# Hybrid recurrent, convolution and memory-attention block followed by product-key expert layer

A Trainium2 kernel in raw Bass, and a series of changes to it. Each change is traced through the code, then its result is given.

The first phase projects prompt and sample tokens in three column blocks on the tensor engine. The scalar engine evacuates PSUM, and the vector engine runs the convolutions, the recurrence scan and the normalizations, followed by attention over memory. The expert phase loops over token tiles and heads: the vector engine picks the top sixteen keys per head, `pool` gathers the chosen rows into the eight `ring` buffers through the index halves `ibuf[0]` and `ibuf[1]`, and dot products, Gelu and diagonal matmuls accumulate the output. Counting semaphores such as `evac_done`, `idx_ready`, `gath`, `diags` and `used` order the engines. `Chain` waits order dependent instructions within the vector engine.

## The inputs

The reference program's inputs, by name, type and shape:

~~~text
x_prompt: float32 [1, 1024, 1024]
x_sample: float32 [8, 8, 1024]
mem_prompt: float32 [1, 256, 1024]
cache_mem_k: float32 [1, 8, 256, 4, 64]
cache_mem_v: float32 [1, 8, 256, 4, 64]
state_lru_conv: float32 [1, 8, 3, 512]
state_lru_h: float32 [1, 8, 512]
state_sc_conv: float32 [1, 8, 2, 256]
w_in: float32 [1, 1024, 2048]
lru_conv_w: float32 [1, 4, 512]
lru_conv_b: float32 [1, 512]
w_rg_a: float32 [1, 8, 64, 64]
b_rg_a: float32 [1, 512]
w_rg_x: float32 [1, 8, 64, 64]
b_rg_x: float32 [1, 512]
lru_lambda: float32 [1, 512]
sc_conv_w: float32 [1, 3, 256]
w_mem_kv: float32 [1, 1024, 512]
g_lru: float32 [1, 512]
g_sc: float32 [1, 256]
g_mem: float32 [1, 256]
w_out: float32 [1, 1024, 1024]
ln1_g: float32 [1, 1024]
ln1_b: float32 [1, 1024]
peer_wq: float32 [1, 1024, 2048]
peer_keys: float32 [1, 8, 2, 128, 128]
peer_u: float32 [1, 16384, 1024]
peer_v: float32 [1, 16384, 1024]
ln2_g: float32 [1, 1024]
ln2_b: float32 [1, 1024]
~~~

## The kernel

This version passes the check below. Parts that the changes do not touch are left out, as marked.

~~~python
import numpy as np
import concourse.bass as bass
from concourse import mybir
F32 = mybir.dt.float32
U32 = mybir.dt.uint32
ALU = mybir.AluOpType
ACT = mybir.ActivationFunctionType
AX = mybir.AxisListType
P = 128
D = 1024
KD = D // P
SEQ, SB, SS = 1024, 8, 8
NS = SB * SS
NT = SEQ + NS
NTD = NT + NS
BLOCKS = [(0, 512), (512, 512), (1024, 64)]
D_LRU, D_SC, D_MEM = 512, 256, 256
CL, CS, CM = D_LRU // P, D_SC // P, D_MEM // P
HD, MH, NM = 64, 4, 256
MC = NM // P
LRU_CONV, SC_CONV = 4, 3
PH, DK, NK, TOPK = 8, 128, 128, 16
SIDES = 2 * PH
SLOTS = PH * TOPK
TILES = SEQ // P
GRP = TOPK
RING = 8
DIAGS = 4
ALPHA = 2.0 ** 0.25
LN_EPS, RMS_EPS = 1e-5, 1e-6
LRU_C = 8.0
LOW = -3.0e38
PARAMS = [("conv_w", LRU_CONV * CL), ("conv_b", CL), ("b_a", CL), ("b_x", CL), ("lam", CL),
          ("sc_w", SC_CONV * CS), ("g", CL + CS + CM), ("h0", CL * SB)]
PCOL, NPAR = {}, 0
for _n, _w in PARAMS:
    PCOL[_n] = NPAR
    NPAR += _w
STATES = [("conv_p", CL * 3), ("h_p", CL), ("sc_p", CS * 2), ("conv_s", CL * SB * 3), ("h_s", CL * SB),
          ("sc_s", CS * SB * 2)]
SCOL, NST = {}, 0
for _n, _w in STATES:
    SCOL[_n] = NST
    NST += _w
class Carver:
    def __init__(self, arena, at):
        self.arena, self.at = arena, at
    def take(self, cols):
        a = self.arena[:, self.at:self.at + cols]
        self.at += cols
        return a
class Chain:
    def __init__(self, eng, sem):
        self.eng, self.sem, self.n = eng, sem, 0
    def did(self, ins):
        ins.then_inc(self.sem, 1)
        self.n += 1
        return self.n
    def wait(self):
        self.eng.wait_ge(self.sem, self.n)
    def link(self, ins):
        self.did(ins)
        self.wait()
    def restart(self):
        self.eng.sem_clear(self.sem)
        self.n = 0
def build(nc, A, O):
    ctx = []
    def sem(name):
        s = nc.semaphore(name)
        ctx.append(s)
        return s.__enter__()
    def sb(name, shape, dt=F32):
        t = nc.sbuf_tensor(name, shape, dt)
        ctx.append(t)
        return t.__enter__()
    ARENA = 50432
    arena_t = sb("arena", [P, ARENA])
    arena = arena_t[:, :]
    w = Carver(arena, 0)
    xT = w.take(KD * NT).rearrange("p (k t) -> p k t", k=KD)
    win = [w.take(KD * P).rearrange("p (k m) -> p k m", k=KD) for _ in range(4)]
    qT = w.take(CM * NT).rearrange("p (c t) -> p c t", c=CM)
    kT = w.take(CM * NM).rearrange("p (c m) -> p c m", c=CM)
    w = Carver(arena, 0)
    wq = w.take(SIDES * KD * DK)
    r = Carver(arena, w.at)
    yT = r.take((CL + CS + CM) * NTD).rearrange("p (c t) -> p c t", t=NTD)
    m = Carver(arena, r.at)
    w_out = r.take(KD * D).rearrange("p (k n) -> p k n", k=KD)
    memT = m.take(KD * NM).rearrange("p (k t) -> p k t", k=KD)
    wkv = m.take(KD * 2 * D_MEM).rearrange("p (k n) -> p k n", k=KD)
    ring = [arena[:, w.at + i * 2 * D:w.at + (i + 1) * 2 * D] for i in range(RING)]
    b = Carver(arena, r.at)
    kvp = b.take(MC * 2 * D_MEM)
    kv_v = kvp.rearrange("p (m n) -> p m n", m=MC)
    wrg = b.take(CL * 2 * P)
    wrg_v = wrg.rearrange("p (c g m) -> p c g m", c=CL, g=2)
    rmsb = b.take(NT)
    a = Carver(arena, b.at)
    rb, ib, db, ab, qb, sq = (b.take(NT) for _ in range(6))
    xl = b.take(3 + SEQ + SB * (3 + SS))
    xc = [b.take(NT) for _ in range(2)]
    gg = [b.take(NT) for _ in range(2)]
    scx = b.take(NT)
    scb, scc = xc[0], gg[0]
    cx = xl[:, 0:2 + SEQ + SB * (2 + SS)]
    ckT = a.take(SB * CM * NM).rearrange("p (b c m) -> p b c m", b=SB, c=CM)
    cv = a.take(SB * MC * D_MEM).rearrange("p (b c n) -> p b c n", b=SB, c=MC)
    prob = [a.take(MH * NM) for _ in range(2)]
    probT = [a.take(MH * NM) for _ in range(2)]
# ... lines 112 to 137 left out
    st = sb("st", [P, NST])
    scst = sb("scst", [P, CS * SB * 2])
    cvst = sb("cvst", [P, CL * SB * 3])
    zero = sb("zero", [P, P])
    small = sb("small", [P, 64])
# ... lines 143 to 152 left out
    eu = sb("eu", [P, TOPK], U32)
    idx_w = sb("idx_w", [P, 2 * SLOTS], U32)
    sc_n = sb("sc_n", [P, SLOTS])
    ga_c = sb("ga_c", [P, SLOTS])
    ex = sb("ex", [P, SLOTS])
    den = sb("den", [P, 2 * PH])
    ibuf = [sb(f"ibuf{i}", [P, RING], U32) for i in range(2)]
    gbuf = sb("gbuf", [P, GRP])
    acts = sb("acts", [P, GRP])
    gel = sb("gel", [P, GRP])
    pt = nc.psum_tensor("ps", [P, 8 * 512], F32)
    ctx.append(pt)
# ... lines 165 to 187 left out
    w_staged, w_used, qt_mm, qt_cp, sk_mm, sk_used = (sem("w_staged"), sem("w_used"), sem("qt_mm"), sem("qt_cp"),
                                                      sem("sk_mm"), sem("sk_used"))
    g_exp_in, g_exp, idx_ready = sem("g_exp_in"), sem("g_exp"), sem("idx_ready")
    gath = [sem(f"gath{i}") for i in range(RING)]
    dots, gelus, diags, used, y_mm, y_free, x1c_free, x1c_ready = (
        sem("dots"), sem("gelus"), sem("diags"), sem("used"), sem("y_mm"), sem("y_free"), sem("x1c_free"),
        sem("x1c_ready"))
    yo_ready, yo_free, v2_done, sd2_done = sem("yo_ready"), sem("yo_free"), sem("v2_done"), sem("sd2_done")
    def pcol(name, i):
        return par[:, PCOL[name] + i:PCOL[name] + i + 1]
    UNITS = [("lru", i, [i, CL + i]) for i in range(CL)] + \
            [("sc", i, [2 * CL + i, 2 * CL + CS + i, 2 * CL + 2 * CS + i]) for i in range(CS)] + \
            [("q", 0, [2 * CL + 3 * CS, 2 * CL + 3 * CS + 1])]
    MORDER = [mm for _, _, ms in UNITS for mm in ms]
    JOB0 = [3 * sum(len(x[2]) for x in UNITS[:k]) for k in range(len(UNITS) + 1)]
    NU = len(UNITS)
    AT = TILES + 1
    NL = TILES + 1
    def seg(buf, halo):
        return buf[:, 0:halo + SEQ], buf[:, halo + SEQ:].rearrange("p (s t) -> p s t", s=SB)
    xlp, xls = seg(xl, 3)
    cxp, cxs = seg(cx, 2)
    def tok(buf):
        return buf[:, 0:SEQ], buf[:, SEQ:NT].rearrange("p (s t) -> p s t", s=SB)
    block = nc.Block()
    ctx.append(block)
    block = block.__enter__()
    @block.sync
    def _(sp):
        def load(name, dst, src):
            sp.dma_start(dst, src).then_inc(ld[name] if isinstance(name, str) else name, 16)
        load("consts", consts[:, :], A["consts"])
        load("par", par[:, :], A["par"])
        load("memT", memT, A["memT"])
        load("wkv", wkv, A["wkv"])
        for i in range(4):
            load(ld_win[i], win[i], A["w_in"][MORDER[i]])
            if i < 3:
                t0, tn = BLOCKS[i]
                load(ld_xT[i], xT[:, :, t0:t0 + tn], A["xT"][:, :, t0:t0 + tn])
        load("cvst", cvst[:, :], A["cvst"])
# ... lines 229 to 261 left out
        def x1T_of(row):
            return O["x1T"][bass.ds(row, P), :].rearrange("p (k t) -> p k t", k=KD)
# ... lines 264 to 267 left out
        with sp.Fori(0, TILES) as tau:
# ... lines 269 to 272 left out
            sp.wait_ge(yo_ready, tau + 1)
            sp.dma_start(O["y"][bass.ds(tau * P, P), :], yout).then_inc(st_y, 16)
            sp.wait_ge(st_y, 16 * (tau + 1))
            sp.nop().then_inc(yo_free, 1)
# ... lines 277 to 280 left out
    def _(pool):
        def turn(turn_no):
            first = turn_no * GRP
            for half in range(2):
                pool.wait_ge(idx_ready, 2 * turn_no + half + 1)
                pool.sem_inc(turned, 1)
                for i in range(RING):
                    s = half * RING + i
                    pool.wait_ge(used, first + s + 1)
                    pool.sem_inc(turned, 1)
                    pool.indirect_dma_start(
                        out=ring[i], out_offset=None, in_=A["uv"],
                        in_offset=bass.IndirectOffsetOnAxis(ap=ibuf[half][:, i:i + 1], axis=0)).then_inc(gath[i], 16)
        with pool.Fori(0, TILES) as tau:
            with pool.Fori(0, PH) as h:
# ... lines 296 to 299 left out
    def _(pe):
# ... lines 301 to 314 left out
        def project(k):
            job = JOB0[k]
            for mm_ in UNITS[k][2]:
                i = MORDER.index(mm_)
                pe.wait_ge(ld_win[i % 4], 16 * (i // 4 + 1))
                for bi, (t0, tn) in enumerate(BLOCKS):
                    if i == 0:
                        pe.wait_ge(ld_xT[bi], 16)
                    if job >= 3:
                        pe.wait_ge(evac_done, job - 2)
# ... lines 325 to 329 left out
        def gates(c_):
            if c_ == 0:
                pe.wait_ge(ld["wrg"], 16)
            pe.wait_ge(conv_done, c_ + 1)
            for bi, (t0, tn) in enumerate(BLOCKS):
                for g in range(2):
                    job = (c_ * 3 + bi) * 2 + g
                    if job >= 2:
                        pe.wait_ge(gate_ev, job - 1)
                    mm(bank[3 + g][:, 0:tn], wrg_v[:, c_, g, :], xc[c_ % 2][:, t0:t0 + tn], start=True, stop=True)\
                        .then_inc(gate_mm, 1)
        def sumsq(k, first, last_, group):
            pe.wait_ge(sq_done, k + 1)
            if first and group:
                pe.wait_ge(rms_root, group)
            for bi, (t0, tn) in enumerate(BLOCKS):
                l_ = mm(bank[5 + bi][:, 0:tn], ones, sq[:, t0:t0 + tn], start=first, stop=last_)
            l_.then_inc(rms_mm, 1)
# ... lines 348 to 354 left out
        def transposes(t, heads):
            pe.wait_ge(s_norm, t + 1)
            if t >= 1:
                pe.wait_ge(t_copied, t)
            for j in range(heads * MC):
                last = nc.tensor.transpose(ps[:, 1024 + j * P:1024 + (j + 1) * P], prob[t % 2][:, j * P:(j + 1) * P],
                                           ident)
            last.then_inc(t_mm, 1)
        def scores(t):
            if t == 0:
                pe.wait_ge(evac_done, JOB0[NU])
            if t >= 1:
                pe.wait_ge(s_exp, t)
            for h in range(MH):
                lo = HD * (h % 2)
                j = (h % 2) * 2 + h // 2
                last = mm(ps[:, j * NM:(j + 1) * NM], qT[lo:lo + HD, h // 2, t * P:(t + 1) * P],
                          kT[lo:lo + HD, h // 2, :], start=True, stop=True)
            last.then_inc(s_mm, 1)
        def values(t):
            pe.wait_ge(t_copied, t + 1)
            if t >= 1:
                pe.wait_ge(ym_done, t)
            pv = probT[t % 2].rearrange("p (h c t) -> p h c t", h=MH, c=MC)
            for h in range(MH):
                lo = HD * (h % 2)
                for c_ in range(MC):
                    last = mm(bank[4][lo:lo + HD, (h // 2) * P:(h // 2) * P + P],
                              kv_v[:, c_, D_MEM + h * HD:D_MEM + (h + 1) * HD], pv[:, (h % 2) * 2 + h // 2, c_, :],
                              start=c_ == 0, stop=c_ == MC - 1)
            last.then_inc(pv_mm, 1)
# ... lines 386 to 393 left out
        pe.wait_ge(ld["ckT"], 16)
        sT = [bank[g][:, 0:NM].rearrange("p (c h b t) -> p c h b t", c=MC, h=2, b=SB) for g in range(2)]
        for c_ in range(MC):
            for h in range(MH):
                lo = HD * (h % 2)
                for b_ in range(SB):
                    q0 = SEQ + b_ * SS
                    last = mm(sT[h % 2][:, c_, h // 2, b_, :], ckT[lo:lo + HD, b_, h // 2, c_ * P:(c_ + 1) * P],
                              qT[lo:lo + HD, h // 2, q0:q0 + SS], start=True, stop=True)
# ... lines 403 to 413 left out
        pe.wait_ge(ld["cv"], 16)
        pv = probT[t % 2].rearrange("p (g c h b t) -> p g c h b t", g=4, c=MC, h=2, b=SB)
        for h in range(MH):
            lo = HD * (h % 2)
            for b_ in range(SB):
                for c_ in range(MC):
                    o0 = (h // 2) * NS + b_ * SS
# ... lines 421 to 427 left out
        def turn_x1(t):
            pe.wait_ge(x1_done, t + 1)
            if t >= 1:
                pe.wait_ge(xt_cp, t)
            for k in range(KD):
                last = nc.tensor.transpose(ps[:, 2048 + k * P:2048 + (k + 1) * P], x1o[t % 2][:, k * P:(k + 1) * P],
                                           ident)
            last.then_inc(xt_mm, 1)
# ... lines 436 to 448 left out
        def query(side, piece, tile):
            if side == 0:
                pe.wait_ge(ld["x1T"], 16 * (tile + 1))
            pe.wait_ge(w_staged, piece + 1)
            pe.wait_ge(qt_cp, piece + 1)
            for k in range(KD):
                last = mm(bank[2][:, 0:P], wst[side][:, k * P:(k + 1) * P], x1Tn[:, k, :], start=k == 0,
                          stop=k == KD - 1)
            last.then_inc(qt_mm, 1)
        def keyscore(side, piece, col):
            pe.wait_ge(qt_cp, piece + 2)
            pe.wait_ge(sk_used, piece + 1)
            mm(bank[3][:, 0:NK], qTs[side], keysT[:, bass.ds(col, NK)], start=True, stop=True).then_inc(sk_mm, 1)
        def turn(turn_no, tile=None, h=None):
            first = turn_no * GRP
            for s in range(GRP):
                pe.wait_ge(diags, first + s + 2)
                pe.wait_ge(gath[s % RING], turn_no * (16 * GRP // RING) + 16 * (s // RING + 1))
                v = ring[s % RING][:, D:2 * D]
                for hf in range(2):
                    last = mm(bank[hf], diag[s % DIAGS], v[:, hf * 512:(hf + 1) * 512], start=False, stop=False)
                last.then_inc(used, 1)
                if tile is None:
                    continue
                if s in (4, 10):
                    query(int(s == 10), tile * SIDES + h * 2 + int(s == 10), tile)
                if s in (8, 14):
                    keyscore(int(s == 14), tile * SIDES + h * 2 + int(s == 14), h * (2 * NK) + int(s == 14) * NK)
        def open_y(tile):
            pe.wait_ge(y_free, tile + 1)
            for hf in range(2):
                mm(bank[hf], zero[:, :], ln[:, hf * 512:(hf + 1) * 512], start=True, stop=False)
        def close_y():
            for hf in range(2):
                last = mm(bank[hf], zero[:, :], ln[:, hf * 512:(hf + 1) * 512], start=False, stop=True)
            last.then_inc(y_mm, 1)
        pe.wait_ge(pe_zero, 1)
        pe.wait_ge(ld["keys"], 16)
        pe.wait_ge(ld["ln"], 16)
        pe.nop().then_inc(qt_mm, 2)
        pe.nop().then_inc(sk_mm, 2)
        pe.wait_ge(ld["x1T"], 16)
        pe.nop().then_inc(used, RING)
        with pe.Fori(0, PH) as h:
            query(0, h * 2, 0)
            keyscore(0, h * 2, h * (2 * NK))
            query(1, h * 2 + 1, 0)
            keyscore(1, h * 2 + 1, h * (2 * NK) + NK)
        with pe.Fori(0, TILES) as tau:
            open_y(tau)
            with pe.Fori(0, PH) as h:
                turn(tau * PH + h, tau + 1, h)
            close_y()
        open_y(TILES)
        with pe.Fori(0, PH // 2) as h:
            turn(h + TILES * PH)
        close_y()
    @block.scalar
    def _(act):
        A_ = nc.scalar.activation
        act.wait_ge(prep_done, 1)
        A_(hb[:, CL:2 * CL], hb[:, 0:CL], ACT.Exp).then_inc(uexp_done, 1)
        def evac(k):
            kind, c_, ms = UNITS[k]
            job = JOB0[k]
            for j in range(len(ms)):
                for bi, (t0, tn) in enumerate(BLOCKS):
                    act.wait_ge(proj_done, job + 1)
                    src = bank[job % 3][:, 0:tn]
                    if bi == 0:
                        if kind == "lru" and j == 0 and k >= 1:
                            act.wait_ge(conv_done, k)
                        if kind == "lru" and j == 1 and k >= 2:
                            act.wait_ge(y_done, k - 1)
                        if kind == "sc" and j == 0:
                            act.wait_ge(y_done, k - 1 + c_)
                    if kind == "lru" and j == 0:
                        dst = xlp[:, 3 + t0:3 + t0 + tn] if bi < 2 else xls[:, :, 3:]
                    elif kind == "lru":
                        dst = gg[c_ % 2][:, t0:t0 + tn]
                    elif kind == "sc":
                        dst = (scb, scc, scx)[j][:, t0:t0 + tn]
                    else:
                        dst = qT[:, j, t0:t0 + tn]
                    if kind == "lru" and j == 0 and bi == 2:
                        src = src.rearrange("p (s t) -> p s t", s=SB)
                    A_(dst, src, ACT.Gelu if kind == "lru" and j else ACT.Copy).then_inc(evac_done, 1)
                    job += 1
        def square(k, src):
            if k >= 1:
                act.wait_ge(rms_mm, k)
            A_(sq, src, ACT.Square).then_inc(sq_done, 1)
        def post_gates(c_):
            if c_ >= 1:
                act.wait_ge(y_done, c_)
            for bi, (t0, tn) in enumerate(BLOCKS):
                for g, (dst, bias) in enumerate(((rb, "b_a"), (ib, "b_x"))):
                    act.wait_ge(gate_mm, (c_ * 3 + bi) * 2 + g + 1)
                    A_(dst[:, t0:t0 + tn], bank[3 + g][:, 0:tn], ACT.Sigmoid, bias=pcol(bias, c_)).then_inc(gate_ev, 1)
            act.wait_ge(gate_ev, (c_ + 1) * 6)
            if c_ == 0:
                act.wait_ge(prep_done, 2)
            A_(rb, rb, ACT.Tanh, scale=hb[:, 7 * CL + c_:7 * CL + c_ + 1]).then_inc(tau_done, 1)
            act.wait_ge(q_ready, c_ + 1)
            A_(qb, qb, ACT.Sqrt, scale=-1.0).then_inc(root_done, 1)
        def rms(group, width):
            done = (CL, CL + CS, CL + CS + CM)[group]
            act.wait_ge(rms_mm, done)
            for bi, (t0, tn) in enumerate(BLOCKS):
                last = A_(rmsb[:, t0:t0 + tn], bank[5 + bi][:, 0:tn], ACT.Sqrt, scale=1.0 / width, bias=eps[:, 0:1])
            last.then_inc(rms_root, 1)
        act.wait_ge(kt_done, CM)
        for e in range(CM):
            A_(kT[:, e, :], bank[2 + e][:, 0:NM], ACT.Copy).then_inc(kt_copied, 1)
        act.wait_ge(ld["par"], 16)
        for k in range(NU):
            evac(k)
            if 1 <= k <= CL:
                post_gates(k - 1)
            if 2 <= k:
                act.wait_ge(y_done, k - 1)
                square(k - 2, yT[:, k - 2, 0:NT])
            if k == NU - 1:
                rms(0, D_LRU)
        act.wait_ge(y_done, CL + CS)
        square(CL + CS - 1, yT[:, CL + CS - 1, 0:NT])
        act.wait_ge(rms_done, 1)
        rms(1, D_SC)
        def attend(t, heads, base):
            act.wait_ge(s_max, t + 1)
            if t >= 2:
                act.wait_ge(t_mm, t - 1)
            for h in range(heads):
                last = A_(prob[t % 2][:, h * NM:(h + 1) * NM], ps[:, base + h * NM:base + (h + 1) * NM], ACT.Exp,
                          scale=HD ** -0.5, bias=small[:, (t % 2) * 16 + 4 + h:(t % 2) * 16 + 5 + h],
                          accum_out=small[:, (t % 2) * 16 + 8 + h:(t % 2) * 16 + 9 + h])
            last.then_inc(s_exp, 1)
        def copyT(t, heads):
            act.wait_ge(t_mm, t + 1)
            if t >= 2:
                act.wait_ge(pv_mm, t - 1)
            A_(probT[t % 2][:, 0:heads * NM], ps[:, 1024:1024 + heads * NM], ACT.Copy).then_inc(t_copied, 1)
        act.wait_ge(rms_done, 2)
        for t in range(TILES):
# ... lines 593 to 596 left out
        act.wait_ge(stt_mm, 1)
        A_(st_s.rearrange("p (g n) -> p g n", g=2), ps[:, 0:D].rearrange("p (g n) -> p g n", g=2)[:, :, 0:NM], ACT.Copy).then_inc(stt_cp, 1)
        attend(TILES, 2, 5 * 512)
        copyT(TILES, 2)
# ... lines 601 to 604 left out
        def dev(t):
            act.wait_ge(var_done, t + 1)
            A_(mv[:, 2:3], mv[:, 1:2], ACT.Sqrt, bias=eps[:, 1:2]).then_inc(sd_done, 1)
        def copy_x1T(t):
            act.wait_ge(xt_mm, t + 1)
            if t >= 2:
                act.wait_ge(st_x1T[t % 2], 16 * (t // 2))
            A_(x1To[t % 2], ps[:, 2048:2048 + D], ACT.Copy).then_inc(xt_cp, 1)
        for t in range(NL):
            dev(t)
# ... lines 615 to 617 left out
        def stage(side, piece, h):
            act.wait_ge(qt_mm, piece + 1)
            A_(wst[side], wq[:, bass.ds(h * (2 * KD * DK) + side * (KD * DK), KD * DK)], ACT.Copy)\
                .then_inc(w_staged, 1)
        def copy_q(side, piece):
            act.wait_ge(qt_mm, piece + 3)
            act.wait_ge(sk_mm, piece + 1)
            A_(qTs[side], bank[2][:, 0:P], ACT.Copy).then_inc(qt_cp, 1)
        act.wait_ge(ld["wq"], 16)
        act.wait_ge(ld["x1"], 16)
        act.nop().then_inc(qt_cp, 1)
        def turn(turn_no, piece=None, h=None):
            first = turn_no * GRP
            for s in range(GRP):
                act.wait_ge(dots, first + s + 1)
                if s == 0:
                    act.wait_ge(diags, first + 1)
                A_(gel[:, s:s + 1], acts[:, s:s + 1], ACT.Gelu).then_inc(gelus, 1)
                if piece is not None:
                    if s in (1, 8):
                        stage(int(s == 8), piece + int(s == 8), h)
                    if s in (7, 13):
                        copy_q(int(s == 13), piece + int(s == 13))
        def gates_exp(tile):
            act.wait_ge(g_exp_in, tile + 1)
            A_(ex[:, :], ex[:, :], ACT.Exp).then_inc(g_exp, 1)
        def next_x1(tile):
            act.wait_ge(ld["x1"], 16 * (tile + 1))
            act.wait_ge(x1c_free, tile + 1)
            A_(x1c, x1n, ACT.Copy).then_inc(x1c_ready, 1)
        def dev2(tile):
            act.wait_ge(v2_done, tile + 1)
            A_(mv[:, 2:3], mv[:, 1:2], ACT.Sqrt, bias=eps[:, 1:2]).then_inc(sd2_done, 1)
        with act.Fori(0, PH) as h:
            for side in range(2):
# ... lines 653 to 666 left out
    def _(dve):
        V = nc.vector
# ... lines 669 to 676 left out
        H = [hb[:, i * CL:(i + 1) * CL] for i in range(8)]
# ... lines 678 to 694 left out
        dve.wait_ge(ld["scst"], 16)
        did(V.memset(xlp[:, 0:3], 0.0))
        chain.wait()
        def save(name, width, c_, src, n_):
            dst = st[:, SCOL[name] + c_ * width:SCOL[name] + (c_ + 1) * width]
            if n_:
                dst = dst.rearrange("p (s t) -> p s t", s=SB)
            return V.tensor_copy(dst, src)
# ... lines 703 to 715 left out
        def conv(k):
            c_ = k
            did(V.tensor_copy(xls[:, :, 0:3], cvst[:, c_ * SB * 3:(c_ + 1) * SB * 3].rearrange("p (s t) -> p s t", s=SB)))
            chain.wait()
            dve.wait_ge(evac_done, JOB0[k] + 3)
            did(save("conv_p", 3, c_, xlp[:, SEQ:SEQ + 3], 0))
            did(save("conv_s", SB * 3, c_, xls[:, :, SS:SS + 3], 1))
            if k >= 2:
                dve.wait_ge(y_done, k - 1)
                dve.wait_ge(gate_mm, (k - 1) * 6)
            taps(xc[c_ % 2], xl, 3, "conv_w", c_, pcol("conv_b", c_))
            dve.nop().then_inc(conv_done, 1)
        def recur(c_):
# ... lines 729 to 740 left out
            b0 = tok(ib)[1][:, :, 0]
            tmp = small[:, 32:32 + SB]
            link(V.tensor_tensor(tmp, a0, par[:, PCOL["h0"] + c_ * SB:PCOL["h0"] + (c_ + 1) * SB], ALU.mult))
            did(V.tensor_tensor(b0, b0, tmp, ALU.add))
            did(V.memset(a0, 0.0))
            chain.wait()
            link(V.tensor_tensor_scan(db, ab, ib, 0.0, ALU.mult, ALU.add))
            did(save("h_p", 1, c_, db[:, SEQ - 1:SEQ], 0))
            did(V.tensor_copy(st[:, SCOL["h_s"] + c_ * SB:SCOL["h_s"] + (c_ + 1) * SB], tok(db)[1][:, :, SS - 1]))
            dve.wait_ge(evac_done, JOB0[c_] + 6)
            link(V.tensor_tensor(yT[:, c_, 0:NT], db, gg[c_ % 2], ALU.mult))
            dve.nop().then_inc(y_done, 1)
        def short_conv(k):
            c_ = UNITS[k][1]
            if c_ == 0:
                did(V.memset(cxp[:, 0:2], 0.0))
            did(V.tensor_copy(cxs[:, :, 0:2], scst[:, c_ * SB * 2:(c_ + 1) * SB * 2].rearrange("p (s t) -> p s t", s=SB)))
            dve.wait_ge(evac_done, JOB0[k] + 9)
            did(V.tensor_tensor(cxp[:, 2:], tok(scc)[0], tok(scx)[0], ALU.mult))
            did(V.tensor_tensor(cxs[:, :, 2:], tok(scc)[1], tok(scx)[1], ALU.mult))
            chain.wait()
            did(save("sc_p", 2, c_, cxp[:, SEQ:SEQ + 2], 0))
            did(save("sc_s", SB * 2, c_, cxs[:, :, SS:SS + 2], 1))
            taps(yT[:, CL + c_, 0:NT], cx, 2, "sc_w", c_, None)
            link(V.tensor_tensor(yT[:, CL + c_, 0:NT], yT[:, CL + c_, 0:NT], scb, ALU.mult))
            dve.nop().then_inc(y_done, 1)
        def norm(group, lo, hi):
            dve.wait_ge(rms_root, group + 1)
            link(V.reciprocal(rmsb, rmsb))
            for k in range(lo, hi):
                did(V.scalar_tensor_tensor(yT[:, k, 0:NT], yT[:, k, 0:NT], pcol("g", k), rmsb, ALU.mult, ALU.mult))
            chain.wait()
            dve.nop().then_inc(rms_done, 1)
# ... lines 774 to 782 left out
        norm(1, CL, CL + CS)
        def biases(t, heads, base):
            o = (t % 2) * 16
            dve.wait_ge(s_mm, t + 1)
            if t >= 2:
                dve.wait_ge(s_norm, t - 1)
            link(V.tensor_reduce(small[:, o:o + heads],
                                 ps[:, base:base + heads * NM].rearrange("p (h m) -> p h m", h=heads), AX.X, ALU.max))
            V.tensor_scalar(small[:, o + 4:o + 4 + heads], small[:, o:o + heads], -HD ** -0.5, None, ALU.mult)\
                .then_inc(s_max, 1)
        def normalize(t, heads):
            o = (t % 2) * 16
            dve.wait_ge(s_exp, t + 1)
            link(V.reciprocal(small[:, o + 12:o + 12 + heads], small[:, o + 8:o + 8 + heads]))
            for h in range(heads):
                pr = prob[t % 2][:, h * NM:(h + 1) * NM]
                did(V.tensor_scalar(pr, pr, small[:, o + 12 + h:o + 13 + h], None, ALU.mult))
            chain.wait()
            dve.nop().then_inc(s_norm, 1)
        def take_y(t):
            dve.wait_ge(pv_mm, t + 1)
            w_ = P if t < TILES else NS
            V.tensor_copy(yT[:, CL + CS:, t * P:t * P + w_],
                          bank[4][:, 0:CM * w_].rearrange("p (c t) -> p c t", c=CM)).then_inc(ym_done, 1)
# ... lines 807 to 815 left out
        norm(2, CL + CS, CL + CS + CM)
        link(V.tensor_copy(yT[:, :, NT:NTD], yT[:, :, SEQ:NT]))
        dve.nop().then_inc(rms_done, 1)
        dve.nop().then_inc(att_done, 1)
        def layernorm(x_, psum, z, dst, gi, var_sem, sd_sem, tile, zsem):
            ins = V.scalar_tensor_tensor(z, x_, ALPHA, psum, ALU.mult, ALU.add)
            link(ins)
# ... lines 823 to 831 left out
            link(V.tensor_tensor(z, z, ln_v[:, gi, :], ALU.mult))
            link(V.tensor_tensor(dst, z, ln_v[:, gi + 1, :], ALU.add))
        dve.wait_ge(ld["ln"], 16)
        for t in range(NL):
# ... lines 836 to 844 left out
        for s_ in (sk_used, x1c_free, y_free, diags):
            dve.nop().then_inc(s_, 1)
        def top16(scr, src, vals, inds):
            link(V.max(vals[:, 0:8], src))
            did(V.max_index(inds[:, 0:8], vals[:, 0:8], src))
            link(V.match_replace(scr, vals[:, 0:8], src, LOW))
            link(V.max(vals[:, 8:16], scr))
            link(V.max_index(inds[:, 8:16], vals[:, 8:16], scr))
        def side_top(side, piece):
            dve.wait_ge(sk_mm, piece + 3)
            link(V.tensor_copy(sk1, bank[3][:, 0:NK]))
            dve.nop().then_inc(sk_used, 1)
            top16(sk2, sk1, val[:, side * TOPK:(side + 1) * TOPK], idx[:, side * TOPK:(side + 1) * TOPK])
        def b3(ap, inner):
            return (ap.unsqueeze(2) if inner else ap.unsqueeze(1)).broadcast_to([P, TOPK, TOPK])
        def head_top(h):
            v3 = cand[0].rearrange("p (i j) -> p i j", i=TOPK)
            oh = onehot.rearrange("p (i j) -> p i j", i=TOPK)
            did(V.tensor_copy(idxf[:, :], idx[:, :]))
            link(V.tensor_tensor(v3, b3(val[:, 0:TOPK], True), b3(val[:, TOPK:], False), ALU.add))
            top16(cand[1], cand[0], top, ci)
            did(V.tensor_scalar(ch[:, 0:TOPK], ci[:, :], 4, None, ALU.logical_shift_right))
            did(V.tensor_scalar(ch[:, TOPK:], ci[:, :], TOPK - 1, None, ALU.bitwise_and))
            chain.wait()
            for sd in range(2):
                link(V.tensor_tensor(oh, b3(ch[:, sd * TOPK:(sd + 1) * TOPK], True), b3(iota16, False), ALU.is_equal))
                link(V.tensor_tensor(oh, oh, b3(idxf[:, sd * TOPK:(sd + 1) * TOPK], False), ALU.mult))
                link(V.tensor_reduce(ef[:, sd * TOPK:(sd + 1) * TOPK], oh, AX.X, ALU.add))
            link(V.scalar_tensor_tensor(eu[:, :], ef[:, 0:TOPK], float(NK), ef[:, TOPK:], ALU.mult, ALU.add))
            for lo, hh in ((0, h), (P // 2, (h + PH // 2) % PH)):
                did(V.tensor_copy(idx_w[lo:lo + P // 2, bass.ds(hh * TOPK + SLOTS, TOPK)], eu[lo:lo + P // 2, :]))
                did(V.tensor_copy(sc_n[lo:lo + P // 2, bass.ds(hh * TOPK, TOPK)], top[lo:lo + P // 2, :]))
            chain.wait()
        def promote(tile):
            s3 = sc_n[:, :].rearrange("p (h k) -> p h k", h=PH)
            e3 = ex[:, :].rearrange("p (h k) -> p h k", h=PH)
            did(V.tensor_copy(idx_w[:, 0:SLOTS], idx_w[:, SLOTS:]))
            link(V.tensor_tensor(e3, s3, s3[:, :, 0:1].broadcast_to([P, PH, TOPK]), ALU.subtract))
            dve.nop().then_inc(g_exp_in, 1)
            dve.wait_ge(g_exp, tile + 1)
            link(V.tensor_reduce(den[:, 0:PH], e3, AX.X, ALU.add))
            link(V.reciprocal(den[:, PH:], den[:, 0:PH]))
            link(V.tensor_tensor(ga_c[:, :].rearrange("p (h k) -> p h k", h=PH), e3,
                                 den[:, PH:].unsqueeze(2).broadcast_to([P, PH, TOPK]), ALU.mult))
        def put_diag(first, s, sel):
            dve.wait_ge(gelus, first + s + 1)
            dve.wait_ge(used, first + s + 1 + RING - DIAGS)
            V.tensor_scalar(diag[s % DIAGS], sel, gel[:, s:s + 1], gbuf[:, s:s + 1], ALU.mult, ALU.mult)\
                .then_inc(diags, 1)
        def turn(turn_no, tile, sel, h, piece=None):
            first = turn_no * GRP
            V.tensor_copy(ibuf[1][:, :], idx_w[:, bass.ds(h * GRP + RING, RING)]).then_inc(idx_ready, 1)
            dve.wait_ge(diags, first + 1)
            link(V.tensor_copy(gbuf[:, :], ga_c[:, bass.ds(h * GRP, GRP)]))
            dve.wait_ge(x1c_ready, tile + 1)
            for s in range(GRP):
                dve.wait_ge(gath[s % RING], turn_no * (16 * GRP // RING) + 16 * (s // RING + 1))
                V.tensor_tensor_reduce(out=junk[s % 2], in0=ring[s % RING][:, 0:D], in1=x1c, scale=1.0, scalar=0.0,
                                       op0=ALU.mult, op1=ALU.add, accum_out=acts[:, s:s + 1]).then_inc(dots, 1)
                if s >= 1:
                    put_diag(first, s - 1, sel)
                if s == RING - 1:
                    V.tensor_copy(ibuf[0][:, :], idx_w[:, bass.ds(h * GRP + GRP, RING)]).then_inc(idx_ready, 1)
                if piece is not None and s == 10:
                    side_top(0, piece)
            put_diag(first, GRP - 1, sel)
            if piece is not None:
                side_top(1, piece + 1)
                head_top(h)
        def finish(tile):
            dve.wait_ge(y_mm, tile + 1)
            dve.wait_ge(yo_free, tile + 1)
            link(V.scalar_tensor_tensor(yout, x1c, ALPHA, ps[:, 0:D], ALU.mult, ALU.add))
            dve.nop().then_inc(y_free, 1)
            dve.nop().then_inc(x1c_free, 1)
            for hf in range(2):
                did(V.bn_stats(bst[:, hf * 6:(hf + 1) * 6], yout[:, hf * 512:(hf + 1) * 512]))
            chain.wait()
            link(V.bn_aggr(mv[:, 0:2], bst[:, :]))
            dve.nop().then_inc(v2_done, 1)
            dve.wait_ge(sd2_done, tile + 1)
            link(V.reciprocal(mv[:, 3:4], mv[:, 2:3]))
            link(V.tensor_scalar(yout, yout, mv[:, 0:1], mv[:, 3:4], ALU.subtract, ALU.mult))
            link(V.tensor_tensor(yout, yout, ln_v[:, 2, :], ALU.mult))
            link(V.tensor_tensor(yout, yout, ln_v[:, 3, :], ALU.add))
            dve.nop().then_inc(yo_ready, 1)
        chain.wait()
        with dve.Fori(0, PH) as h:
            chain.restart()
            side_top(0, h * 2)
            side_top(1, h * 2 + 1)
            head_top(h)
        chain.restart()
        promote(0)
        V.tensor_copy(ibuf[0][:, :], idx_w[:, 0:RING]).then_inc(idx_ready, 1)
        with dve.Fori(0, TILES) as tau:
            with dve.Fori(0, PH) as h:
                chain.restart()
                turn(tau * PH + h, tau, ident, h, (tau + 1) * SIDES + h * 2)
            chain.restart()
            promote(tau + 1)
            finish(tau)
        with dve.Fori(0, PH // 2) as h:
            chain.restart()
            turn(h + TILES * PH, TILES, fold, h)
        chain.restart()
        finish(TILES)
    for x in reversed(ctx):
        x.__exit__(None, None, None)
INPUTS = ["consts", "par", "cvst", "scst", "wrg", "memT", "wkv", "w_in", "xT", "w_out", "ln", "ckT", "cv", "x_tok",
          "wq", "keys", "uv"]
def kernel(**inp):
    import concourse.bacc as bacc
    from concourse.bass_utils import run_bass_kernel_spmd
    i = {k: np.asarray(v) for k, v in inp.items()}
    def cols(v, n):
        v = v.reshape(-1, n, P)
        return np.ascontiguousarray(v.transpose(2, 1, 0).reshape(P, -1))
    xs = i["x_sample"].reshape(NS, D)
    x_tok = np.concatenate([i["x_prompt"][0], xs, xs])
    xT = np.concatenate([i["x_prompt"][0], xs]).T
    def by_k(m):
        return np.ascontiguousarray(m.reshape(-1, P, m.shape[1]).transpose(1, 0, 2))
    wrg = np.zeros((P, CL, 2, P), np.float32)
    for g, name in enumerate(("w_rg_a", "w_rg_x")):
        for h in range(2 * CL):
            lo = HD * (h % 2)
            wrg[lo:lo + HD, h // 2, g, lo:lo + HD] = i[name][0, h]
    par = np.concatenate([
        cols(i["lru_conv_w"][0], CL), cols(i["lru_conv_b"][0], CL), cols(i["b_rg_a"][0], CL),
        cols(i["b_rg_x"][0], CL), cols(i["lru_lambda"][0], CL), cols(i["sc_conv_w"][0], CS),
        cols(i["g_lru"][0], CL), cols(i["g_sc"][0], CS), cols(i["g_mem"][0], CM),
        cols(i["state_lru_h"][0], CL)], axis=1)
    half = np.arange(P) % NS
    consts = np.concatenate([np.eye(P), half[:, None] == half[None, :], np.ones((P, P)),
                             np.tile(np.arange(TOPK), (P, 1))], axis=1).astype(np.float32)
    w_in = i["w_in"][0].reshape(KD, P, -1, P).transpose(2, 1, 0, 3)
    ck = i["cache_mem_k"][0].reshape(SB, NM, CM, P).transpose(3, 0, 2, 1)
    cv = i["cache_mem_v"][0].reshape(SB, MC, P, D_MEM).transpose(2, 0, 1, 3)
    wq = i["peer_wq"][0].reshape(KD, P, SIDES, DK).transpose(1, 2, 0, 3)
    keys = i["peer_keys"][0].reshape(SIDES, NK, DK).transpose(2, 0, 1)
# ... lines 986 to 997 left out
    for name in INPUTS:
        arr = np.ascontiguousarray(arrays[name], dtype=np.float32)
        feeds["in_" + name] = arr
        A[name] = nc.dram_tensor("in_" + name, arr.shape, F32, kind="ExternalInput").ap()
    O = {}
    for name, shape in (("kv", (NM, 2 * D_MEM)), ("states", (P, NST)), ("y", ((TILES + 1) * P, D))):
        O[name] = nc.dram_tensor("out_" + name, shape, F32, kind="ExternalOutput").ap()
    for name in ("x1", "x1T"):
        O[name] = nc.dram_tensor("scratch_" + name, ((TILES + 1) * P, D), F32).ap()
# ... lines 1007 to 1009 left out
    def state(name, n, *rest):
        w = n * int(np.prod(rest, dtype=int))
        v = st[:, SCOL[name]:SCOL[name] + w].reshape(P, n, *rest)
        axes = list(range(2, 2 + len(rest))) + [1, 0]
        return np.ascontiguousarray(v.transpose(axes)).reshape(*rest, n * P)
    return (
        y[:SEQ].reshape(1, SEQ, D), y[SEQ:SEQ + NS].reshape(SB, SS, D),
        kv[:, :D_MEM].reshape(1, 1, NM, MH, HD), kv[:, D_MEM:].reshape(1, 1, NM, MH, HD),
        state("conv_p", CL, 3)[None, None], state("h_p", CL, 1)[None], state("sc_p", CS, 2)[None, None],
        state("conv_s", CL, SB, 3)[None], state("h_s", CL, SB)[None], state("sc_s", CS, SB, 2)[None])
~~~

## The check

Each version is built for the chip and then run in the instruction-level simulator with its race detector on. The run must end, and the outputs must be finite and agree with the reference within bounds. A version can fail by a data race (a PSUM bank conflict among them), a semaphore race, a deadlock, NaN or inf, wrong values, a read of memory that it has not written, or a refusal by the build. The simulator fills memory that was never written with NaN and refuses most reads of bytes that still belong to an earlier tile.

## Change 1, to the kernel above

~~~diff
--- before.py
+++ after.py
@@ -13,7 +13,8 @@
 NS = SB * SS
 NT = SEQ + NS
 NTD = NT + NS
-BLOCKS = [(0, 512), (512, 512), (1024, 64)]
+BLOCKS = [(0, 384), (384, 384), (768, 320)]
+LASTP = SEQ - 768
 D_LRU, D_SC, D_MEM = 512, 256, 256
 CL, CS, CM = D_LRU // P, D_SC // P, D_MEM // P
 HD, MH, NM = 64, 4, 256
@@ -523,7 +524,10 @@
                         if kind == "sc" and j == 0:
                             act.wait_ge(y_done, k - 1 + c_)
                     if kind == "lru" and j == 0:
-                        dst = xlp[:, 3 + t0:3 + t0 + tn] if bi < 2 else xls[:, :, 3:]
+                        dst = xlp[:, 3 + t0:3 + min(t0 + tn, SEQ)]
+                        if bi == 2:
+                            A_(xls[:, :, 3:], src[:, LASTP:].rearrange("p (s t) -> p s t", s=SB), ACT.Copy)
+                            src = src[:, 0:LASTP]
                     elif kind == "lru":
                         dst = gg[c_ % 2][:, t0:t0 + tn]
                     elif kind == "sc":
@@ -893,7 +897,6 @@
                 .then_inc(diags, 1)
         def turn(turn_no, tile, sel, h, piece=None):
             first = turn_no * GRP
-            V.tensor_copy(ibuf[1][:, :], idx_w[:, bass.ds(h * GRP + RING, RING)]).then_inc(idx_ready, 1)
             dve.wait_ge(diags, first + 1)
             link(V.tensor_copy(gbuf[:, :], ga_c[:, bass.ds(h * GRP, GRP)]))
             dve.wait_ge(x1c_ready, tile + 1)
@@ -903,8 +906,9 @@
                                        op0=ALU.mult, op1=ALU.add, accum_out=acts[:, s:s + 1]).then_inc(dots, 1)
                 if s >= 1:
                     put_diag(first, s - 1, sel)
-                if s == RING - 1:
-                    V.tensor_copy(ibuf[0][:, :], idx_w[:, bass.ds(h * GRP + GRP, RING)]).then_inc(idx_ready, 1)
+                if s % RING == RING - 1:
+                    V.tensor_copy(ibuf[s // RING][:, :], idx_w[:, bass.ds(h * GRP + (GRP + s + 1 - RING), RING)])\
+                        .then_inc(idx_ready, 1)
                 if piece is not None and s == 10:
                     side_top(0, piece)
             put_diag(first, GRP - 1, sel)
@@ -936,7 +940,8 @@
             head_top(h)
         chain.restart()
         promote(0)
-        V.tensor_copy(ibuf[0][:, :], idx_w[:, 0:RING]).then_inc(idx_ready, 1)
+        for i in range(2):
+            V.tensor_copy(ibuf[i][:, :], idx_w[:, i * RING:(i + 1) * RING]).then_inc(idx_ready, 1)
         with dve.Fori(0, TILES) as tau:
             with dve.Fori(0, PH) as h:
                 chain.restart()
~~~

The change re-cuts the token blocks to 384, 384 and 320 columns, splits the last `lru` evacuation into prompt and sample copies, and refills both `ibuf` halves one turn ahead. Two things are to be checked: whether `src` and `dst` of the final `A_` in `evac` address matching elements when `bi == 2`, and whether each `idx_ready` count that `pool` awaits implies the right indices in that `ibuf` half.

Block 2 covers columns 768 to 1087, so `LASTP` is 256. The inner `A_` sends `src[:, LASTP:]`, 64 columns as 8 by 8, to `xls[:, :, 3:]`. The kept `src.rearrange("p (s t) -> p s t", s=SB)` views columns 0 to 255 as eight abutting runs of 32, still one ascending walk. `dst` is columns 771 to 1026 of `xlp`, also 256. Each operand carries its own step and count pairs, so element meets element. The inner `A_` has no increment, but the final `A_` follows it in the scalar engine's in-order queue and raises `evac_done`, as `rms` does with three writes of `rmsb` and one `rms_root`.

The prologue raises `idx_ready` to 2, and each turn adds one at `s == 7` and one at `s == 15`. Increment 2T+1 is therefore the `ibuf[0]` copy for turn T, and increment 2T+2 is the `ibuf[1]` copy. Their offsets, `h * GRP + 16` and `h * GRP + 24`, are the next turn's two halves. At `h = 7` they fall on head 0 of the next tile, which `head_top` completed at `h = 4`.

By `s == 7` every `gath` has been awaited at 32T+16, by `s == 15` at 32T+32, so the old readers are finished. The `gbuf` `link` in each turn separates successive writes of a half.

Verdict: it passes the check.

Result: the version passed the check.

## Change 2, to the kernel above

~~~diff
--- before.py
+++ after.py
@@ -893,7 +893,6 @@
                 .then_inc(diags, 1)
         def turn(turn_no, tile, sel, h, piece=None):
             first = turn_no * GRP
-            V.tensor_copy(ibuf[1][:, :], idx_w[:, bass.ds(h * GRP + RING, RING)]).then_inc(idx_ready, 1)
             dve.wait_ge(diags, first + 1)
             link(V.tensor_copy(gbuf[:, :], ga_c[:, bass.ds(h * GRP, GRP)]))
             dve.wait_ge(x1c_ready, tile + 1)
~~~

The change removes the copy at the head of the vector engine's `turn` that fills `ibuf[1]` and increments `idx_ready`. Two things are to be checked: whether `idx_ready` still reaches `2 * turn_no + half + 1` for both halves of every turn, and whether `ibuf[1]` holds the current turn's last eight indices when `pool` gathers with it.

`idx_ready` gets 1 before the loop and now one more per turn, from the copy at `s == RING - 1`. In turn 0, `pool` passes its half 0 wait at 1 and issues eight gathers. Those let the vector engine run `s = 0` to `7`, whose copy into `ibuf[0]` raises the count to 2. That meets the half 1 threshold of turn 0, although the copy filled the other half.

Half 1 also needs `used` at 9: `RING` gives 8 and the tensor engine adds one after row 0. `pool` then issues `pool.indirect_dma_start` with `ibuf[half][:, i:i + 1]`, `half` being 1. The removed line carried `h * GRP + RING` onward into `ibuf[1]`; the two copies left both name `ibuf[0]`. The offsets come from memory never written.

A second fault lies behind it. Turn 1 half 0 needs 3, which the copy at `s == 7` of turn 1 would supply, but the vector engine first waits at `s = 0` for `gath[0]` at 48, which that same half must deliver. The half 1 gathers of turn 0 precede this circle, so the unwritten read is met first.

Verdict: it reads memory that it has not written, or goes out of bounds.

Result: the version read memory that it had not written, or went out of bounds.

~~~text
RuntimeError: Attempt to read data for sbuf tensor ibuf1 (id: 32) accessed memory that's uninitialized
~~~

## Change 3, on top of change 1

~~~diff
--- before.py
+++ after.py
@@ -534,8 +534,6 @@
                         dst = (scb, scc, scx)[j][:, t0:t0 + tn]
                     else:
                         dst = qT[:, j, t0:t0 + tn]
-                    if kind == "lru" and j == 0 and bi == 2:
-                        src = src.rearrange("p (s t) -> p s t", s=SB)
                     A_(dst, src, ACT.Gelu if kind == "lru" and j else ACT.Copy).then_inc(evac_done, 1)
                     job += 1
         def square(k, src):
@@ -897,6 +895,7 @@
                 .then_inc(diags, 1)
         def turn(turn_no, tile, sel, h, piece=None):
             first = turn_no * GRP
+            V.tensor_copy(ibuf[1][:, :], idx_w[:, bass.ds(h * GRP + RING, RING)]).then_inc(idx_ready, 1)
             dve.wait_ge(diags, first + 1)
             link(V.tensor_copy(gbuf[:, :], ga_c[:, bass.ds(h * GRP, GRP)]))
             dve.wait_ge(x1c_ready, tile + 1)
~~~

The change drops the `src.rearrange` before the final `A_` in `evac` and adds a copy into `ibuf[1]`, with an `idx_ready` increment, at the head of the vector `turn`. Two things are to be checked: whether `src` and `dst` of that `A_` agree for every block, and whether `idx_ready` increments per turn match `pool`'s waits, so that no gather reads an `ibuf` half being written.

For block 2, `src` is now plain `src[:, 0:LASTP]`, 256 columns, and `dst` is columns 771 to 1026 of `xlp`, also 256. Blocks 0 and 1 pair 384 columns with 384. The evacuation agrees.

The version it starts from puts `idx_ready` at 2 before the loop and adds two per turn; the head copy makes three, against two waits of `pool`. The count runs ahead, yet `used` still holds the gathers back: half 1 of turn 0 needs 9, hence row 0 consumed after `put_diag(first, s - 1, sel)` at `s = 1`, which follows the head copy.

The two writers are not ordered. `promote(0)` ends in a `link`; then the prologue copies into `ibuf[0]` and `ibuf[1]`. `chain.restart()` clears the semaphore and the count but waits for nothing, and the first copy of `turn` writes `ibuf[1]` again. The `gbuf` `link` comes after it. The Trainium skill's VectorE page says the DRAIN between vector instructions is no data-visibility fence. At `h = 0` both copies carry `idx_w[:, 8:16]`, so a chip would hold the same bytes; the detector's rule is what breaks.

Verdict: it fails with a data race.

Result: the version failed with a data race.

~~~text
RaceCondition: Single-core race (core 0)
WRITE(ibuf1) without proper synchronization with prior op WRITE(ibuf1) which is DVE instruction #571, but this WRITE is only synchronized with DVE instructions through #569.
Prior Instruction I-3373 : DVE TensorCopy out=[dt.uint32@ibuf1_set:[[8, 128], [1, 8]]] in=[dt.uint32@idx_w_set+8:[[256, 128], [1, 8]]]  update:S[idx_ready]++1
Current Instruction I-3385 : DVE TensorCopy out=[dt.uint32@ibuf1_set:[[8, 128], [1, 8]]] in=[dt.uint32@idx_w_set:R[DVE_tmp_3392][[256, 128], [1, 8]]]  update:S[idx_ready]++1
~~~

## Change 4, to the kernel above

~~~diff
--- before.py
+++ after.py
@@ -936,7 +936,8 @@
             head_top(h)
         chain.restart()
         promote(0)
-        V.tensor_copy(ibuf[0][:, :], idx_w[:, 0:RING]).then_inc(idx_ready, 1)
+        for i in range(2):
+            V.tensor_copy(ibuf[i][:, :], idx_w[:, i * RING:(i + 1) * RING]).then_inc(idx_ready, 1)
         with dve.Fori(0, TILES) as tau:
             with dve.Fori(0, PH) as h:
                 chain.restart()
~~~

The change fills both `ibuf[0]` and `ibuf[1]` before the main loop, each with an `idx_ready` increment, and leaves the copies inside `turn` as they are. Two things are to be checked: whether the copy into `ibuf[1]` at the head of `turn` is ordered against gathers reading it, and whether `pool`'s wait on `idx_ready` for half 0 implies that `ibuf[0]` has been refilled for that turn.

In turn 0 the head copy writes `ibuf[1]`, and `pool` gathers with that half only once `used` reaches 9. `RING` gives 8, and the ninth follows the diagonal of row 0, which `put_diag` issues at `s = 1`, after the head copy. In later turns, the previous turn's gathers were awaited through `gath` by its `s = 15`, before the head copy. Copy and gathers are ordered.

After the prologue `idx_ready` is 2, so the head copy of turn 0 makes 3. Half 0 of turn 1 waits for 3, and the refill of `ibuf[0]` at `s == 7` is only increment 4. The count no longer implies the refill. The wait for `used` at 17 does: it needs nine rows consumed, hence the diagonal of row 8, issued after that refill.

What remains is write against write. The last vector wait before the loop is the closing `link` of `promote(0)`. Then come the copies into `ibuf[0]` and `ibuf[1]`, a `chain.restart()` that waits for nothing, and the head copy into `ibuf[1]`. Nothing awaits the earlier write. Both read `idx_w[:, 8:16]`, so on a chip the bytes would agree; the race detector rejects the missing order.

Verdict: it fails with a data race.

Result: the version failed with a data race.

~~~text
RaceCondition: Single-core race (core 0)
WRITE(ibuf1) without proper synchronization with prior op WRITE(ibuf1) which is DVE instruction #571, but this WRITE is only synchronized with DVE instructions through #569.
Prior Instruction I-3369 : DVE TensorCopy out=[dt.uint32@ibuf1_set:[[8, 128], [1, 8]]] in=[dt.uint32@idx_w_set+8:[[256, 128], [1, 8]]]  update:S[idx_ready]++1
Current Instruction I-3381 : DVE TensorCopy out=[dt.uint32@ibuf1_set:[[8, 128], [1, 8]]] in=[dt.uint32@idx_w_set:R[DVE_tmp_3388][[256, 128], [1, 8]]]  update:S[idx_ready]++1
~~~

## Change 5, on top of change 1

~~~diff
--- before.py
+++ after.py
@@ -534,8 +534,6 @@
                         dst = (scb, scc, scx)[j][:, t0:t0 + tn]
                     else:
                         dst = qT[:, j, t0:t0 + tn]
-                    if kind == "lru" and j == 0 and bi == 2:
-                        src = src.rearrange("p (s t) -> p s t", s=SB)
                     A_(dst, src, ACT.Gelu if kind == "lru" and j else ACT.Copy).then_inc(evac_done, 1)
                     job += 1
         def square(k, src):
~~~

The change removes the rearrangement of `src` by `SB` that preceded the final `A_` in `evac` for the last `lru` block. Two things are to be checked: whether the two-dimensional `src[:, 0:LASTP]` matches the slice of `xlp` that it fills, and whether the separate copy into `xls`, which increments no semaphore, is complete when `conv` passes its wait on `evac_done`.

For `bi == 2`, `t0` is 768 and `tn` is 320, so `src` becomes `src[:, 0:LASTP]`, columns 0 to 255 of the bank. `dst` is `xlp[:, 3 + t0:3 + min(t0 + tn, SEQ)]`, columns 771 to 1026, which is 256 as well. Both are one contiguous run, so token 768 + n goes to column 771 + n. Blocks 0 and 1 pair 384 with 384.

The copy into `xls[:, :, 3:]` is issued on the scalar engine just before the final `A_`, which carries `.then_inc(evac_done, 1)`. `conv` waits for `JOB0[k] + 3`, the increment of this third job. The Trainium skill's PSUM page makes the ScalarE queue strict FIFO and lets an attached increment fire on completion, so the count covers the earlier copy. `rms` uses the same arrangement: three writes of `rmsb`, one `rms_root`.

The neighbouring hazards are covered too. `project` reuses a bank after `pe.wait_ge(evac_done, job - 2)`, the same increment, and the next `lru` unit writes `xls` only after `act.wait_ge(conv_done, k)`.

Verdict: it passes the check.

Result: the version passed the check.
